# A change to a kernel

A Trainium2 kernel in raw Bass. Each change is traced through the code before it is run; then its result is given, and at the end why.

## The inputs

From the reference program:

~~~python
D_MODEL = 1024
BATCH = 1
SEQ = 256
DEPTH = 1
DEC_BATCH = 8
DEC_SEQ = 8
PAST_LEN = 2048
PAGE_SIZE = 128
HEAD_DIM = 64
N_ATTN_HEADS = 12
D_ATTN = N_ATTN_HEADS * HEAD_DIM
D_CONV = D_MODEL - D_ATTN
CONV_WIDTH = 3
BRANCHES = ((128, 1), (512, 4), (2048, 16))
W_MAX = 2048
Q_BLOCK = 128
NUM_BUCKETS = 32
MAX_DISTANCE = 2048
N_EXPERTS = 32
TOP_K = 4
D_FF = D_MODEL
SWIGLU_LIMIT = 7.0
SWIGLU_ALPHA = 1.702
EXPERT_BLOCK = 128
DEEPNORM_ALPHA = (2 * DEPTH) ** 0.25
DEEPNORM_BETA = (8 * DEPTH) ** -0.25
LN_EPS = 1e-5
RMS_EPS = 1e-6
NEG_INF = -1e30
D_IN = 3 * D_ATTN + 3 * D_CONV
SPLITS = [D_ATTN, 2 * D_ATTN, 3 * D_ATTN, 3 * D_ATTN + D_CONV, 3 * D_ATTN + 2 * D_CONV]
kernel_name = 'hymba_dilated_conv_moe_step'
_drawn_inputs = setup_inputs
def setup_inputs(seed: int = 0) -> dict:
    key = jax.random.key(seed)
    ks = jax.random.split(key, 32)
    f32 = jnp.float32
    def nrm(k, shape, s):
        return s * jax.random.normal(k, shape, f32)
    n_keep = min(W_MAX, PAST_LEN)
    dm = D_MODEL
    return {
        'x_prompt': nrm(ks[0], (BATCH, SEQ, dm), 1.0),
        'x_sample': nrm(ks[1], (DEC_BATCH, DEC_SEQ, dm), 1.0),
        'cache_k': nrm(ks[2], (DEPTH, DEC_BATCH, n_keep, N_ATTN_HEADS, HEAD_DIM), 1.0),
        'cache_v': nrm(ks[3], (DEPTH, DEC_BATCH, n_keep, N_ATTN_HEADS, HEAD_DIM), 1.0),
        'state_conv': nrm(ks[4], (DEPTH, DEC_BATCH, CONV_WIDTH - 1, D_CONV), 1.0),
        'c_prompt': nrm(ks[5], (BATCH, dm), 1.0),
        'c_sample': nrm(ks[6], (DEC_BATCH, dm), 1.0),
        'w_ada': nrm(ks[7], (DEPTH, dm, 6 * dm), 0.2 * dm ** -0.5),
        'b_ada': nrm(ks[8], (DEPTH, 6 * dm), 0.01),
        'w_in': nrm(ks[9], (DEPTH, dm, D_IN), dm ** -0.5),
        'conv_w': nrm(ks[10], (DEPTH, CONV_WIDTH, D_CONV), CONV_WIDTH ** -0.5),
        'norm_attn_g': 1.0 + nrm(ks[11], (DEPTH, D_ATTN), 0.1),
        'norm_conv_g': 1.0 + nrm(ks[12], (DEPTH, D_CONV), 0.1),
        'w_o': nrm(ks[13], (DEPTH, dm, dm), DEEPNORM_BETA * dm ** -0.5),
        'ln1_g': 1.0 + nrm(ks[14], (DEPTH, dm), 0.1),
        'ln1_b': nrm(ks[15], (DEPTH, dm), 0.01),
        'rel_bias': nrm(ks[16], (NUM_BUCKETS, N_ATTN_HEADS), 0.5),
        'router_w': nrm(ks[17], (DEPTH, dm, N_EXPERTS), dm ** -0.5),
        'router_b': nrm(ks[18], (DEPTH, N_EXPERTS), 0.01),
        'w_up': nrm(ks[19], (DEPTH, N_EXPERTS, dm, 2 * D_FF), dm ** -0.5),
        'b_up': nrm(ks[20], (DEPTH, N_EXPERTS, 2 * D_FF), 0.01),
        'w_down': nrm(ks[21], (DEPTH, N_EXPERTS, D_FF, dm), DEEPNORM_BETA * D_FF ** -0.5),
        'b_down': nrm(ks[22], (DEPTH, N_EXPERTS, dm), 0.01),
        'ln2_g': 1.0 + nrm(ks[23], (DEPTH, dm), 0.1),
        'ln2_b': nrm(ks[24], (DEPTH, dm), 0.01),
    }
def setup_inputs(seed=0):
    import zlib
    import numpy as np
    out = dict(_drawn_inputs(seed))
    spreads = {}
    factors = {'router_b': 2.753, 'b_up': 8.0, 'b_down': 8.0, 'ln2_b': 5.71}
    for name, (base, spread) in spreads.items():
        noise = np.random.default_rng([zlib.crc32(name.encode()), seed]).standard_normal(out[name].shape)
        drawn = base * np.exp(spread * noise) if base else spread * noise
        out[name] = __import__('jax').numpy.asarray(drawn.astype(out[name].dtype))
    for name, factor in factors.items():
        out[name] = (out[name] * factor).astype(out[name].dtype)
    return out
~~~

## The kernel

This version passes the check below. Parts that the changes do not touch are left out, as marked.

~~~python
import concourse.bass as bass
from concourse import mybir
from contextlib import ExitStack
D = 1024
KC = D // 128
NE = 32
FF = 1024
HEADS, HD = 12, 64
DA, DC = HEADS * HD, 256
AC, CC = DA // 128, DC // 128
SEQ, NB, NS = 256, 8, 8
NTOK = SEQ + NB * NS
# ... lines 13 to 18 left out
TILES = [(0, 128), (128, 128), (256, 64)]
# ... lines 20 to 23 left out
ROUNDS = 4
ITEMS = ROUNDS * NE
# ... lines 26 to 30 left out
def lay_consts():
    at = 0
    for name, n in (("ident", 128), ("tri", 128), ("iota", 128), ("ones", 128), ("rep_p", 128), ("rep_s", 64)):
# ... lines 34 to 37 left out
class Chain:
    def __init__(self, eng, sem):
        self.eng, self.sem, self.n, self.before, self.off = eng, sem, 0, 0, 0
    def __call__(self, ins):
        ins.then_inc(self.sem, 1)
        self.n += 1
        self.eng.wait_ge(self.sem, self.n + self.off)
# ... lines 45 to 50 left out
        self.before = turns * self.per + self.before
        self.off = self.before
def layer_kernel(nc, t, out, scratch, vectors):
    ctx = ExitStack()
    with ctx:
        def sem(name):
# ... lines 57 to 59 left out
        ps = ctx.enter_context(nc.psum_tensor("ps", [128, 4096], F32))
        def view(at, *dims):
            n = 1
            for d in dims:
                n *= d
            assert at + n <= TOTAL, (at, n)
            v = arena[:, at:at + n]
            if len(dims) == 2:
                v = v.rearrange("p (a b) -> p a b", a=dims[0])
            elif len(dims) == 3:
                v = v.rearrange("p (a b c) -> p a b c", a=dims[0], b=dims[1])
            return v
        def bank(b, a=0, z=512):
            return ps[:, 512 * b + a:512 * b + z]
        W = 0
        up_w = view(W, KC, 2 * FF)
        dn_w = view(W + KC * 2 * FF, KC, D)
# ... lines 77 to 87 left out
        P = 24576
        consts = view(P, NCONST)
        P += NCONST
        ada_sb = view(P, 3, 512)
        P += 1536
        rows_t = view(P, 2, 32); P += 64
        g_attn = view(P, 8); P += 8
        z_last = view(P, 2, 18); P += 36
        z_nat = view(P, DC); P += 256
        rw_sb = view(P, KC, NE); P += 256
        rb_sb = view(P, NE); P += 32
        relb = view(P, 12); P += 12
        bias_sel = view(P, 2, 96); P += 192
# ... lines 101 to 108 stand in the diff
        st = view(P, 96); P += 96
        idx_u = view(P, 8).bitcast(U32); P += 8
        idx_f = view(P, 8); P += 8
        lead = view(P, 8); P += 8
        place = view(P, 128); P += 128
        R1, R2 = P, P + 3072
        R3 = R2 + 3072
        R4 = R3 + 8192
        R5 = R4 + 6144
        R6 = R5 + 1316 + 640
# ... lines 119 to 122 left out
        ones = consts[:, 384:512]
# ... lines 124 to 132 left out
        x1 = view(R1, 3, D)
        mod_p = view(W + 18 * D, 3, D)
        mod_s = view(W + 21 * D, 3, 512)
# ... lines 136 to 139 left out
        u2 = view(R2, 3, D)
        u_t = view(R3, KC, NTOK)
        k_nat = view(R3 + 2560, 3, DA)
        b_rows = view(R3 + 4864, 3, 512)
        c_sb = view(R3 + 6400, D)
        ada_t = view(R3 + 7424, 4, 128)
        c_t = view(R3 + 7936, KC, 32)
        hot_s = view(R3 + 4864, 2, SB)
        log_s = view(R3, SB)
        wo_sb = view(R3, KC, D)
        y_gated = view(R3, 2, 512)
        gate_y = view(R3 + 1024, 512)
        gate_s = view(R3 + 1536, 512)
        acc_s = view(R3 + 2048, 512)
        act_g = view(R3 + 3072, 2, 512)
        act_s = view(R3 + 4096, 2, 512)
        act_l = view(R3 + 5120, 2, 512)
        b_up = view(R3 + 6144, 2 * FF)
        fin_y = view(R3 + 4096, 3, D)
        x_in = view(R4, 3, D)
        sig_c = view(R4 + 3 * D, D)
        rows = view(R4 + 4 * D, DC)
        g_rows = view(R4 + 4 * D + DC, 128)
        q_t = view(R4, AC, NTOK)
        k_t = view(R4 + 1920, AC, NTOK)
        v_nat = view(R4 + 3840, 3, DA)
        sq_a = [view(R2 + 1504, AC, SEQ), view(R4 + 2 * D, AC, 64)]
# ... lines 167 to 173 stand in the diff
        a_t = view(R4 + 1024, 2, 512)
        y_sb = view(R4 + 2048, 2, 512)
        sel = view(R4 + 3072, 3, CAP)
        sel_g = view(R4 + 3456, 3, 4, 64)
        sel_t = view(R4 + 4224, 2, 384)
        z_p = view(R5, 2, SEQ + 2)
        z_s = view(R5 + 516, 2, 80)
        c_gate = view(R5 + 676, 2, NTOK)
        y_c = view(R5 + 1316, 2, NTOK)
        o_t = view(R6, AC, NTOK)
        tab_hot = view(R6, 384)
        tab_log = view(R6 + 384, 384)
        tab_sb = view(R6 + 768, 384)
# ... lines 187 to 192 stand in the diff
        def in_halves(rows):
            return rows.rearrange("q (h j) -> q h j", h=2)
        rank_t = view(R5 + 3 * D + NTOK, 3, ITEMS + 1)
        wada_d = t["w_ada"][0].rearrange("(k p) n -> p k n", p=128)
        win_d = t["w_in"][0].rearrange("(k p) n -> p k n", p=128)
# ... lines 198 to 202 left out
        vec_out, mod_in, mod_late, x_late = sem("vec_out"), sem("mod_in"), sem("mod_late"), sem("x_late")
        ring_in = [sem(f"ring_in{s}") for s in range(SLOTS)]
        rw_in = sem("rw_in")
        ada_used, ada_late, hot_in, k_high_in, v_in, wo_in = map(
            sem, ("ada_used", "ada_late", "hot_in", "k_high_in", "v_in", "wo_in"))
        k_low_in = [sem(f"k_low_in{half}") for half in range(2)]
        up_in = [sem(f"up_in{m}") for m in range(KC // 2)]
        dn_in = [sem(f"dn_in{m}") for m in range(KC // 2)]
        bup_in, bup_used, up_used, dn_used = map(sem, ("bup_in", "bup_used", "up_used", "dn_used"))
        const_in, c_in, rows_in, bada_in, bada_late, x_ready, tabc_in = map(
            sem, ("const_in", "c_in", "rows_in", "bada_in", "bada_late", "x_ready", "tabc_in"))
        zeroed, sig_done, c_ready, ct_done, ct_ready, rows_done, rows_ready = map(
            sem, ("zeroed", "sig_done", "c_ready", "ct_done", "ct_ready", "rows_done", "rows_ready"))
        xt_done, xt_copied, ada_ready, adat_done, u_ready = map(
            sem, ("xt_done", "xt_copied", "ada_ready", "adat_done", "u_ready"))
        tab_done, tab_ready, scr_out, hb_in, pb_done, pb_ready = map(
            sem, ("tab_done", "tab_ready", "scr_out", "hb_in", "pb_done", "pb_ready"))
        proj_done, proj_act, proj_dve = map(sem, ("proj_done", "proj_act", "proj_dve"))
        kn_done, kn_dve, kn_act, zl_ready, zn_done, zn_ready = map(
            sem, ("kn_done", "kn_dve", "kn_act", "zl_ready", "zn_done", "zn_ready"))
        out_kv, out_y = sem("out_kv"), sem("out_y")
        sb_done, sb_ready, bsel_ready = sem("sb_done"), sem("sb_ready"), sem("bsel_ready")
        ps_done, pmax_ready, pexp_ready, pnorm_ready, pt_done, pt_copied, pv_done, po_copied = map(
            sem, ("ps_done", "pmax_ready", "pexp_ready", "pnorm_ready", "pt_done", "pt_copied", "pv_done", "po_copied"))
        qbd_ready, kt_done, kt_dve, kt_act, s_done, s_max, s_exp, st_done, st_act, st_dve = map(
            sem, ("qbd_ready", "kt_done", "kt_dve", "kt_act", "s_done", "s_max", "s_exp", "st_done", "st_act", "st_dve"))
        v_used, sv_done, om_ready, so_done, so_copied = map(
            sem, ("v_used", "sv_done", "om_ready", "so_done", "so_copied"))
        tail_in, sq_ready, og_ready, ss_done, var_ready, sd_ready, wo_done = map(
            sem, ("tail_in", "sq_ready", "og_ready", "ss_done", "var_ready", "sd_ready", "wo_done"))
        u2_ready, u2t_done, u2t_ready, lg_done, neg_ready, ex_ready, masks_ready = map(
            sem, ("u2_ready", "u2t_done", "u2t_ready", "lg_done", "neg_ready", "ex_ready", "masks_ready"))
        rank_done, route_ready, gt_done, ln1_scaled, acc_ready, late_in, ln2_in, cleared, x1_kept, ln1_in, xs_in = map(
            sem, ("rank_done", "route_ready", "gt_done", "ln1_scaled", "acc_ready", "late_in", "ln2_in", "cleared", "x1_kept", "ln1_in", "xs_in"))
        sel_ready, selg_ready, y_ready = sem("sel_ready"), sem("selg_ready"), sem("y_ready")
        g_ready, sig_ready, a_ready, at_done, at_ready = (
            [sem(f"{name}_{v}") for v in "ab"] for name in ("g_ready", "sig_ready", "a_ready", "at_done", "at_ready"))
# ... lines 240 to 245 stand in the diff
        UNITS += [("k", c, DA + 128 * c, "dve") for c in range(AC)]
        UNITS += [("v", (tt, 0), 2 * DA, "act") for tt in range(3)]
        UNITS += [("v", (tt, 1), 2 * DA + 512, "dve") for tt in range(3)]
        UNITS += [("B", c, 3 * DA + 128 * c, "act") for c in range(CC)]
        for c in range(CC):
            UNITS += [("C", c, 3 * DA + DC + 128 * c, "act"), ("h", c, 3 * DA + 2 * DC + 128 * c, "dve")]
        VW = {0: 512, 1: 256}
# ... lines 253 to 258 stand in the diff
        LAG = 4
        KN_AT = {12: 0, 13: 1, 14: 2}
        def copied(u):
            return sum(1 for w in UNITS[:u + 1] if w[3] == UNITS[u][3])
        LATE = next(u for u, w in enumerate(UNITS) if w[0] == "B")
# ... lines 264 to 282 left out
        def _(sp):
            sp.dma_start(consts, t["consts"]).then_inc(const_in, 16)
            for n, what in enumerate(RING):
# ... lines 286 to 288 left out
                if n == 2:
                    for j in range(4):
                        src = t["b_ada"].rearrange("o (m j c) -> j o m c", m=3, j=4)[j]
                        sp.dma_start(b_rows[32 * j:32 * j + 32, 0:1], src[:, 0:1].to_broadcast([32, 1, 512])
# ... lines 293 to 349 left out
            sp.dma_start(ln1[0], t["ln1_g"][0:1, :].to_broadcast([128, D])).then_inc(ln1_in, 16)
            sp.wait_ge(vec_out, 64)
            sp.wait_ge(s_done, NB)
            sp.dma_start(ln1[1], t["ln1_b"][0:1, :].to_broadcast([128, D])).then_inc(ln1_in, 16)
# ... lines 354 to 383 left out
            sp.wait_ge(route_ready, 1)
            items = sp.value_load(flag_i[0:1, 0:1], min_val=NE, max_val=ITEMS)
# ... lines 386 to 405 left out
        def _(pool):
# ... lines 407 to 430 left out
            for h in range(2):
                pool.dma_start(y_sb[64 * h:64 * h + NE, 0, :], t["b_down"][0][:, 512 * h:512 * h + 512]).then_inc(late_in, 16)
# ... lines 433 to 446 left out
            for a, name in enumerate(("ln2_g", "ln2_b")):
                pool.dma_start(ln2[a], t[name][0:1, :].to_broadcast([128, D])).then_inc(ln2_in, 16)
                for p in range(2):
                    pool.dma_start(in_halves(ln2_s[a][64 * p:64 * p + 64]),
                                   part_of(t[name][0:1, :].to_broadcast([64, D]), p)).then_inc(ln2_in, 16)
        @block.scalar
        def _(act):
# ... lines 454 to 472 left out
            for j in range(4):
                src = t["b_ada"].rearrange("o (m j c) -> j o m c", m=3, j=4)[j]
                act.dma_start(b_rows[32 * j:32 * j + 32, 1:3], src[:, 1:3].to_broadcast([32, 2, 512])).then_inc(bada_late, 16)
            def act_keys(tt):
                n = TILES[tt][1]
                act.wait_ge(kn_done, tt + 1)
                nc.scalar.copy(k_nat[0:n, tt, 512:DA], bank(7)[0:n, 0:256]).then_inc(kn_act, 1)
            def act_unit(u):
# ... lines 481 to 485 left out
                elif kind == "C":
                    ins = nc.scalar.copy(c_gate[:, c, :], src[:, 0:NTOK])
                elif kind == "B":
                    ins = nc.scalar.copy(y_c[:, c, :], src[:, 0:NTOK])
                elif c[0] == 2:
                    for part in range(2):
                        ins = nc.scalar.copy(v_nat[0:64, 2, 256 * part:256 * part + 256], src[64 * part:64 * part + 64, 0:256])
                else:
                    n = TILES[c[0]][1]
                    ins = nc.scalar.copy(v_nat[0:n, c[0], 0:512], src[0:n, 0:512])
# ... lines 496 to 502 left out
            def act_turned(kt, b, chunks=(1, 3, 5)):
                for c in chunks:
                    w = 512 if kt < 2 else 256
                    act.wait_ge(kt_done, b * 18 + kt * AC + c + 1)
                    nc.scalar.copy(kt_sb[:, c, 512 * kt:512 * kt + w], bank(key_bank(kt * AC + c), 0, w)).then_inc(kt_act, 1)
            def act_first_turned(n):
# ... lines 509 to 511 left out
                nc.scalar.copy(kt_sb[:, c, 512 * kt:512 * kt + w], bank(first_key_bank(n), 0, w)).then_inc(kt_act, 1)
            for s in range(HEADS + LAG + 1):
                if s < HEADS:
                    act.wait_ge(pmax_ready, s + 1)
                    for q, (a, z) in enumerate(((0, 128), (128, 384))):
                        ins = nc.scalar.activation(p_soft[:, s % 3, a:z], p_soft[:, s % 3, a:z], ACT.Exp,
                                                   bias=st[:, 4 * (s % 2) + 2 + q:4 * (s % 2) + 3 + q],
                                                   accum_out=st[:, 8 + 2 * (s % 2) + q:9 + 2 * (s % 2) + q])
                    ins.then_inc(pexp_ready, 1)
                if 2 <= s <= HEADS + 1:
# ... lines 522 to 525 left out
                    nc.scalar.copy(p_turn[:, h % 2, :], bank(2 + h % 2, 0, 384)).then_inc(pt_copied, 1)
                if s > LAG and s < HEADS + LAG and (s - LAG) % 2 == 1:
                    c = (s - LAG) // 2
                    act.wait_ge(pv_done, s - LAG + 1)
                    nc.scalar.copy(o_t[:, c, 0:SEQ], bank(4 + c % 2, 0, SEQ)).then_inc(po_copied, 1)
# ... lines 531 to 536 left out
            def act_norm(g):
                act.wait_ge(var_ready, 2 * g + 1)
                nc.scalar.activation(norm_rep[g], norm_rep[g], ACT.Sqrt).then_inc(sd_ready, 1)
            def act_batch(b, more):
                act.wait_ge(s_max, b + 2)
                nc.scalar.activation(prob[0:96, :], prob[0:96, :], ACT.Exp, bias=st[0:96, 14:15],
# ... lines 543 to 548 left out
                nc.scalar.copy(pt_sb[:, 0:5, :], bank(5, 0, 480).rearrange("p (a b) -> p a b", a=5)).then_inc(st_act, 1)
            act_norm(0)
            with act.Fori(0, NB - 1) as b:
                act_batch(b, True)
            act_batch(NB - 1, False)
            def act_root(tt):
# ... lines 555 to 583 stand in the diff
            nc.scalar.copy(sel_t[64:64 + NE, 0, 0:NTOK], bank(6, 0, NTOK)[0:NE]).then_inc(selt_ready, 1)
            act.wait_ge(late_in, 32)
            act.sem_inc(y_ready, 1)
            with act.Fori(0, items) as i:
                now_b = act.value_load(flag_i[0:1, bass.ds(i + 1, 1)], min_val=0, max_val=1)
                next_b = act.value_load(flag_i[0:1, bass.ds(i + 2, 1)], min_val=0, max_val=1)
# ... lines 590 to 594 left out
                def turned(v):
                    act.wait_ge(at_done[v], i + 1)
                    w = 256 if v else 512
                    nc.scalar.copy(a_t[:, v, 0:w], bank(2 * v, 0, w)).then_inc(at_ready[v], 1)
# ... lines 599 to 603 left out
                with act.If(next_b > 0):
                    gathered(2, i + 2)
                with act.Else():
                    gathered(1, i + 2)
                turned(0)
                with act.If(now_b > 0):
                    turned(1)
# ... lines 611 to 615 left out
                with act.If(now_b > 0):
                    output_free()
                    for j in range(4):
                        at = 64 * (j // 2)
                        nc.scalar.copy(y_sb[at:at + EXTRA, 1, 256 * (j % 2):256 * (j % 2) + 256],
                                       bank(2, 0, 256)[32 * j:32 * j + EXTRA])
                    nc.scalar.copy(y_sb[:, 0, :], bank(3)).then_inc(y_ready, 1)
                    act.wait_ge(selt_done, i + 2)
                    nc.scalar.copy(sel_t[:, 0, 0:320], bank(4, 0, 320))
                    nc.scalar.copy(sel_t[:, 1, 0:320], bank(5, 0, 320)).then_inc(selt_ready, 1)
                with act.Else():
                    output_free()
                    nc.scalar.copy(y_sb[:, 0, :], bank(3)).then_inc(y_ready, 1)
                    act.wait_ge(selt_done, i + 2)
                    nc.scalar.copy(sel_t[:, 0, 0:320], bank(4, 0, 320)).then_inc(selt_ready, 1)
            nc.scalar.activation(st[0:1, 95:96], ones[0:1, 0:1], ACT.Sqrt)
# ... lines 632 to 636 left out
        def _(dve):
# ... lines 638 to 658 left out
            v_.tensor_tensor(ada_sb[:, 0, :], bank(ADA_BANK[0]), b_rows[:, 0, :], ALU.add).then_inc(ada_ready, 1)
# ... lines 660 to 869 left out
            def modulate(tt):
                w, mv, mod = width(tt), 50 + 4 * tt, mod_p if tt < 2 else mod_s
                V(v_.scalar_tensor_tensor(u2[:, tt, 0:w], mix[:, tt % 2, 0:w], st[:, mv + 2:mv + 3], mod[:, 1, :],
                                          ALU.mult, ALU.add))
                dve.sem_inc(u2_ready, 1)
            def keep_part(x, gain, bias, mean, root):
                V(v_.scalar_tensor_tensor(x, x, mean, gain, ALU.subtract, ALU.mult))
                V(v_.scalar_tensor_tensor(x, x, root, bias, ALU.mult, ALU.add))
# ... lines 878 to 888 left out
            def residual(tt):
                residual_sums(tt)
                residual_norm(tt)
                modulate(tt)
            def dve_batch(b, first, more):
                dve.wait_ge(s_done, b + 1)
                at = b * -NS + SB - 64
                v_.scalar_tensor_tensor(prob[0:96, NCACHE:NCACHE + 64], ps[0:96, NCACHE:NCACHE + 64], 1.0,
                                        s_bias[0:96, bass.ds(at, 64)], ALU.mult, ALU.add)
                V(v_.tensor_tensor_reduce(prob[0:96, 0:NCACHE], ps[0:96, 0:NCACHE], s_bias[0:96, 0:NCACHE], 1.0, -3e38,
                                          ALU.add, ALU.max, st[0:96, 12:13]))
# ... lines 900 to 902 left out
                if more and not first:
                    queries(bass.ds(b * NS + SEQ + NS, NS))
                if not first:
# ... lines 906 to 908 left out
                if not first:
# ... lines 910 to 913 left out
                if first:
# ... lines 915 to 920 left out
                V(v_.reciprocal(st[0:96, 17:18], st[0:96, 15:16]))
# ... lines 922 to 941 left out
            dve.wait_ge(so_copied, NB)
            dve.wait_ge(po_copied, AC)
            dve.wait_ge(out_kv, 96)
            squares(1)
# ... lines 946 to 968 stand in the diff
                    ins = v_.scalar_tensor_tensor(rank_t[a:a + n, tt, 0:NE], rank_ps[0:n], 1.0, mask_t[0:n, tt, :],
                                                  ALU.add, ALU.mult)
                V(ins)
            def later_rounds(tt):
                rk = rank_t[:, tt, :]
# ... lines 974 to 987 stand in the diff
                for tt in range(2):
                    v_.tensor_scalar(sel[:, tt, :], place[:, 0:CAP], rank_t[:, tt, bass.ds(i, 1)], None, ALU.is_equal)
                for p in range(2):
                    a, z = 64 * p, 64 * p + 64
# ... lines 992 to 994 left out
            def choose_gated(i):
                for tt, (_, n) in enumerate(TILES):
                    ins = v_.tensor_scalar(
                        sel_g[0:n, tt].rearrange("p (v d) s -> p v d s", v=2),
                        place[0:n, :].rearrange("p (v s) -> p v s", v=2).unsqueeze(2).to_broadcast([n, 2, 2, 64]),
                        rank_t[0:n, tt, bass.ds(i, 1)], gate_t[0:n, tt, bass.ds(i, 1)], ALU.is_equal, ALU.mult)
                ins.then_inc(selg_ready, 1)
            def add_back(tt, banks):
                if tt == 2:
                    both = ps[:, 512 * banks[0]:512 * banks[0] + 1024].rearrange("p (h n) -> p h n", h=2)
                    return v_.tensor_tensor(in_halves(acc_s), in_halves(acc_s), both[:, :, 0:256], ALU.add)
                for h in range(2):
                    rows = x1[:, tt, 512 * h:512 * h + 512]
                    ins = v_.tensor_tensor(rows, rows, bank(banks[h]), ALU.add)
                return ins
            def gate_output(blocks, turn_no):
                dve.wait_ge(y_ready, turn_no)
                for v in range(blocks):
# ... lines 1013 to 1019 stand in the diff
                v_.tensor_scalar(flag_f[0:1, 1 + NE * r:1 + NE * r + NE], cnt[0:1, :], float(CAP * r + MAIN) + 0.5, None, ALU.is_gt)
            V(v_.tensor_scalar(st[0:1, 45:46], st[0:1, 44:45], CAP + 0.5, float(NE), ALU.is_gt, ALU.mult))
            for r in range(2, ROUNDS):
                V(v_.tensor_scalar(st[0:1, 46:47], st[0:1, 44:45], CAP * r + 0.5, float(NE), ALU.is_gt, ALU.mult))
# ... lines 1024 to 1039 stand in the diff
            dve.sem_inc(x1_kept, 1)
            dve.wait_ge(acc_ready, 1)
            dve.wait_ge(gate_in, 32)
            gate_output(1, 1)
            items = dve.value_load(flag_i[0:1, 0:1], min_val=NE, max_val=ITEMS)
            with dve.Fori(0, items) as i:
                V.enter(i, 4)
                now_b = dve.value_load(flag_i[0:1, bass.ds(i + 1, 1)], min_val=0, max_val=1)
                next_b = dve.value_load(flag_i[0:1, bass.ds(i + 2, 1)], min_val=0, max_val=1)
                dve.wait_ge(ga_done, i + 1)
# ... lines 1050 to 1052 left out
                def swiglu(v):
# ... lines 1054 to 1057 left out
                    V(v_.scalar_tensor_tensor(l, l, 1.0, g, ALU.add, ALU.mult))
# ... lines 1059 to 1070 left out
                with dve.If(next_b > 0):
                    gathered_turned(2, i + 2)
                with dve.Else():
                    dve.sem_inc(extra_copied, 1)
                    gathered_turned(1, i + 2)
# ... lines 1076 to 1082 left out
            V.leave(items)
# ... lines 1084 to 1087 left out
            def last_norm(tt, x, y):
# ... lines 1089 to 1091 left out
                V(v_.reciprocal(st[:, q + 16:q + 17], st[:, q + 15:q + 16]))
                V(v_.scalar_tensor_tensor(y, x, st[:, q + 12:q + 13], gb[0], ALU.subtract, ALU.mult))
                V(v_.scalar_tensor_tensor(y, y, st[:, q + 16:q + 17], gb[1], ALU.mult, ALU.add))
                dve.sem_inc(y_done, 1)
            def last_sums(tt, x):
# ... lines 1097 to 1106 left out
                v_.tensor_scalar(st[:, q + 14:q + 15], st[:, q + 13:q + 14], LN_EPS, None, ALU.add).then_inc(var_ready, 1)
            dve.wait_ge(ln2_in, 96)
            dve.wait_ge(sc_done, items * 3 + 1)
            last_sums(0, totals[0])
            last_norm(0, totals[0], fin_y[:, 0, :])
            dve.wait_ge(sc_done, items * 3 + 2)
            last_sums(1, totals[1])
            dve.wait_ge(gate_s_in, 256)
            dve.wait_ge(sc_done, items * 3 + 3)
# ... lines 1116 to 1121 left out
        def _(pe):
            mm = nc.tensor.matmul
            def turn(o, i, n):
                return nc.tensor.transpose(o, i, ident[0:n, 0:n])
# ... lines 1126 to 1133 left out
            turn(bank(6, 64, 72), g_rows[0:8, :], 8).then_inc(rows_done, 1)
# ... lines 1135 to 1183 left out
            for n in range(4, len(RING)):
# ... lines 1185 to 1189 left out
                for u in [u for u, unit in enumerate(UNITS[:LATE]) if block_lo <= unit[2] < block_lo + 512]:
# ... lines 1191 to 1196 left out
                    if kind == "k":
# ... lines 1198 to 1201 left out
                        mm(bank(6 + c % 2), anti, hb[:, 2 * c:2 * c + 2, :], start=True, stop=True).then_inc(pb_done, 1)
# ... lines 1203 to 1254 left out
            for s in range(HEADS + LAG + 1):
                if s < HEADS:
# ... lines 1257 to 1261 left out
                    mm(bank(s % 2, 128, 384), q[:, 128:256], k[:, 0:256], start=True, stop=True).then_inc(ps_done, 1)
                if LAG <= s < HEADS + LAG:
# ... lines 1264 to 1273 left out
                    mm(o[:, 128:256], vv[:, 1], pt[:, 256:384], start=False, stop=True).then_inc(pv_done, 1)
# ... lines 1275 to 1317 left out
            def heads_apart(b):
                pe.wait_ge(om_ready, b + 1)
                for r in range(2):
                    ins = mm(bank(7, 352 + 24 * r, 376 + 24 * r), o_mask[0:96, 128 * r:128 * r + 128],
                             query_sum[0:96].rearrange("p a b -> p (a b)"), start=True, stop=True)
                ins.then_inc(so_done, 1)
            def output(tt, h, cs):
                a, n = TILES[tt]
                for c in cs:
                    lhs = o_t[:, c, a:a + n] if c < AC else y_c[:, c - AC, a:a + n]
                    ins = mm(bank(2 * tt + h)[0:n], lhs, wo_sb[:, c, 512 * h:512 * h + 512],
                             start=c == 0, stop=c == KC - 1)
                return ins
            def output_sample():
                a, n = TILES[2]
                for c in range(KC):
                    lhs = o_t[:, c, a:a + n] if c < AC else y_c[:, c - AC, a:a + n]
                    for p in range(2):
                        ins = mm(bank(4)[64 * p:64 * p + 64], lhs, part_of(wo_sb[:, c, :], p),
                                 start=c == 0, stop=c == KC - 1)
                ins.then_inc(wo_done, 1)
            def pe_batch(b, first, more):
# ... lines 1340 to 1347 left out
                if not first:
# ... lines 1349 to 1356 left out
                if not first:
# ... lines 1358 to 1361 left out
                if not first:
# ... lines 1363 to 1367 left out
                for j in range(KB + 1):
                    o = bank(5, 96 * j, 96 * j + 96) if j < 5 else (
                        bank(6, 96 * j - 480, 96 * j - 384) if j < KB else bank(7, 256, 352)[0:64])
                    ins = turn(o, prob[0:96, 128 * j:min(128 * j + 128, NCACHE + 64)], 96)
                    if j in (4, KB - 1, KB):
                        ins.then_inc(st_done, 1)
            def values(b):
# ... lines 1375 to 1377 left out
                for j in range(KB + 1):
                    for g in range(3):
                        n = 128 if j < KB else 64
                        rhs = v_sb[:, j, 256 * g:256 * g + 256] if j < KB else v_nat[0:64, 2, 256 * g:256 * g + 256]
                        ins = mm(bank(7, 0, 256)[32 * g:32 * g + 32], pt_sb[0:n, j, 32 * g:32 * g + 32], rhs,
# ... lines 1383 to 1387 left out
            with pe.Fori(1, NB - 1) as b:
                pe_batch(b, False, True)
            pe_batch(NB - 1, False, False)
            output(0, 1, range(KC)).then_inc(wo_done, 1)
# ... lines 1392 to 1411 stand in the diff
            sums_of_squares(1)
            output(1, 1, range(2, KC)).then_inc(wo_done, 1)
# ... lines 1414 to 1421 stand in the diff
                rank_ps = bank(3, NE * tt, NE * tt + NE) if tt < 2 else bank(2, 0, NE)
                for s in parts:
                    m = TILES[s][1]
                    ins = mm(rank_ps[0:n], tri[0:m, 0:n] if s == tt else ones[0:m, 0:n],
                             mask_t[0:m, s, :], start=s == 0, stop=s == tt)
                return ins
            pe.wait_ge(masks_ready, 1)
            ranks(0, (0,))
            ranks(1, (0, 1)).then_inc(rank_done, 1)
# ... lines 1431 to 1437 stand in the diff
            ranks(2, (2,))
            counts(2).then_inc(rank_done, 1)
            def turn_gates():
# ... lines 1441 to 1447 stand in the diff
                           start=tt == 0, stop=False)
                for p in range(2):
# ... lines 1450 to 1455 stand in the diff
                            mm(bank(5, 0, 256)[32 * j:32 * j + 32], sel[:, tt, MAIN:CAP],
                               u2[:, tt, 256 * j:256 * j + 256], start=tt == 0, stop=False, tile_position=(0, 32 * j))
                    for j in range(4):
                        h, p = j // 2, j % 2
# ... lines 1460 to 1470 stand in the diff
                    for part in range(2):
                        for h in range(2):
                            ins = mm(bank(banks[h], 0, 256)[64 * part:64 * part + 64], sel_t[64 * h:64 * h + 64, v, 256:320],
                                     y_sb[64 * h:64 * h + 64, v, 256 * part:256 * part + 256],
                                     start=first and v == 0, stop=v == blocks - 1)
                return ins
            def scatter(tt, banks, blocks, first=True):
                for v in range(blocks):
                    for h in range(2):
                        ins = mm(bank(banks[h]), sel_t[64 * h:64 * h + 64, v, 128 * tt:128 * tt + 128],
                                 y_gated[64 * h:64 * h + 64, v, :], start=first and v == 0, stop=v == blocks - 1)
                return ins
            def kept_rows(tt, banks):
                for h in range(2):
                    mm(bank(banks[h]), ident, x1[:, tt, 512 * h:512 * h + 512], start=True, stop=False)
            def kept_rows_sample(banks):
                for h in range(2):
                    for part in range(2):
                        mm(bank(banks[h], 0, 256)[64 * part:64 * part + 64], ident[:, 64 * part:64 * part + 64],
                           acc_s[:, 256 * h:256 * h + 256], start=True, stop=False)
            def last_rows(blocks):
                scatter(0, (0, 1), blocks, first=False).then_inc(sc_done, 1)
                kept_rows(1, (6, 7))
                scatter(1, (6, 7), blocks, first=False).then_inc(sc_done, 1)
                kept_rows_sample((2, 3))
                scatter_sample((2, 3), blocks, first=False).then_inc(sc_done, 1)
# ... lines 1497 to 1510 stand in the diff
                pe.wait_ge(bup_in, i * 32 + 32)
                def up_bias(v):
                    for part in range(2):
                        for h in range(2):
                            row = b_up[0:1, FF * part + 512 * h:FF * part + 512 * h + 512]
                            if v:
                                at = 64 * part + 32 * h
                                ins = mm(bank(2)[at:at + 32], ones[0:1, 0:32], row, start=True, stop=False,
                                         tile_position=(0, at))
                            else:
                                row = b_up[64 * part:64 * part + 1, FF * part + 512 * h:FF * part + 512 * h + 512]
                                ins = mm(bank(part)[64 * h:64 * h + 64], ones[64 * part:64 * part + 1, 0:64], row,
                                         start=True, stop=False)
                    return ins
                def up_main(k):
                    at = 128 * (k % 4) + 64 * (k // 4)
                    for part in range(2):
                        for h in range(2):
                            ins = mm(bank(part)[64 * h:64 * h + 64], xe_t[:, 0, at:at + 64],
# ... lines 1530 to 1532 left out
                def up_extra(k):
                    at = 128 * (k % 2) + 32 * (k // 2)
                    for part in range(2):
                        for h in range(2):
                            col = 64 * part + 32 * h
                            ins = mm(bank(2)[col:col + 32], xe_t[:, 1, at:at + 32],
# ... lines 1539 to 1541 left out
                def up(blocks):
                    if blocks == 2:
                        pe.wait_ge(y_ready, i + 1)
                    for v in range(blocks):
                        ins = up_bias(v)
                    ins.then_inc(bup_used, 1)
                    for k4 in range(0, KC, 4):
                        for k in range(k4, k4 + 4):
# ... lines 1550 to 1552 left out
                            if blocks == 1:
                                ins.then_inc(up_used, 1)
                        if blocks == 2:
# ... lines 1556 to 1561 left out
                next_b = pe.value_load(flag_i[0:1, bass.ds(i + 2, 1)], min_val=0, max_val=1)
                pe.wait_ge(sel_ready, i + 2)
                pe.wait_ge(selt_ready, i + 1)
                with pe.If(next_b < 1):
                    gather(1)
                with pe.Else():
                    gather(2)
                def turn_act(v):
                    p = 64 if v else 128
                    for c in range(4):
                        ins = turn(bank(2 * v, p * c, p * c + p), act_g[0:p, v, 128 * c:128 * c + 128], p)
                    ins.then_inc(at_done[v], 1)
                def add_up(tt, blocks):
                    scatter(tt, ((6, 7), (4, 5))[tt], blocks).then_inc(sc_done, 1)
# ... lines 1576 to 1626 left out
                def add_last(blocks):
                    scatter_sample((6, 7), blocks).then_inc(sc_done, 1)
                pe.wait_ge(extra_copied, i + 2)
# ... lines 1630 to 1649 left out
            pe.wait_ge(xe_ready, items + 1)
            kept_rows(0, (0, 1))
            pe.wait_ge(selt_ready, items + 1)
            pe.wait_ge(yg_ready, items + 1)
            pe.wait_ge(y_ready, items + 1)
            pe.wait_ge(sc_added, items * 3 + 1)
# ... lines 1656 to 1659 left out
def norm_sums(V, v_, x, split, st, mv, var_ready):
# ... lines 1661 to 1669 left out
    v_.tensor_scalar(st[:, 35:36], st[:, mv + 1:mv + 2], LN_EPS, None, ALU.add).then_inc(var_ready, 1)
# ... lines 1671 to 1738 left out
~~~

## The check

Each version is built for the chip and then run in the instruction-level simulator with its race detector on. The run must end, and the outputs must be finite and agree with the reference within bounds. A version can fail by a data race, a semaphore race, a deadlock, NaN or inf, wrong values, a read of memory that it has not written, or a refusal by the build. The simulator fills memory that was never written with NaN and refuses most reads of bytes that still belong to an earlier tile.

## Change 1, to the kernel above

~~~diff
--- before.py
+++ after.py
@@ -101,8 +101,6 @@
         log_sel = view(P, 96); P += 96
         gate_t = view(P, 3, ITEMS + 1); P += 3 * (ITEMS + 1)
         mask_t = view(P, 3, NE); P += 96
-        lg = view(P, NE); P += NE
-        ex = view(P, NE); P += NE
         flag_f = z_nat[:, 0:ITEMS + 2]
         flag_i = view(P, ITEMS + 2).bitcast(I32); P += ITEMS + 2
         cnt = view(P, NE); P += NE
@@ -167,7 +165,7 @@
         sq_c = [view(R5, CC, SEQ), view(R4 + 2 * D + 384, CC, 64)]
         norm_rep = [view(R5 + CC * SEQ, 2, SEQ), view(R4 + 2 * D + 512, 2, 64)]
         mix = view(R4, 2, D)
-        u2_t = view(R4 + 3 * D, KC, 128)
+        u2_t = [view(R4 + 3 * D, KC, 128), view(R3 + 3 * D, KC, 128)]
         ln1 = [view(R5, D), view(W + 16 * D, D)]
         xe_t = view(R4, 2, 512)
         xe_nat = view(R4 + 4992, 2, 512)
@@ -187,6 +185,8 @@
         anti = view(R6 + 1152, 128)
         ln2 = [view(R5, D), view(R5 + D, D)]
         sel_s = view(R2 + 2560, 2, CAP)
+        lg = view(R5 + 2 * D, 3, NE)
+        ex = view(R5 + 2 * D + 3 * NE, 3, NE)
         ln2_s = [view(R1 + 2560, 512), view(R3 + 2560, 512)]
         def part_of(rows, p):
             return rows.rearrange("q (h c) -> q h c", h=2)[:, :, 256 * p:256 * p + 256]
@@ -240,6 +240,7 @@
         ga_done, xn_ready, gathered_turned_done, xe_ready, selt_done, selt_ready, sc_done, sc_added = map(
             sem, ("ga_done", "xn_ready", "gathered_turned_done", "xe_ready", "selt_done", "selt_ready", "sc_done", "sc_added"))
         y_done, extra_copied = sem("y_done"), sem("extra_copied")
+        main_done, main_copied, main_turned = map(sem, ("main_done", "main_copied", "main_turned"))
         y_cleared, gate_in, gate_s_in, yg_ready = map(sem, ("y_cleared", "gate_in", "gate_s_in", "yg_ready"))
         ch_v, ch_end = sem("vector_chain"), sem("vector_chain_at_the_end")
         UNITS = [("q", c, 128 * c, "act") for c in range(AC)]
@@ -253,6 +254,7 @@
         PB = 4
         ADA_BANK = (0, 4, 5)
         LOGITS = (5, 0, 4)
+        TURNED = (6, 2, 6)
         RING = [("ada", 0, kp) for kp in range(4)] + [("win", 0), ("win", 1), ("win", 2)]
         RING += [("ada", 1, 0), ("ada", 1, 1), ("ada", 1, 2), ("win", 3), ("ada", 1, 3), ("ada", 2, 0), ("ada", 2, 1),
                  ("win", 4), ("ada", 2, 2), ("ada", 2, 3), ("win", 5)]
@@ -555,29 +557,36 @@
                 act.wait_ge(var_ready, (2, 4, 5)[tt])
                 nc.scalar.activation(st[:, 36:37], st[:, 35:36], ACT.Sqrt).then_inc(sd_ready, 1)
             def act_turn(tt):
+                if tt == 2:
+                    act.wait_ge(lg_done, 1)
                 for h in range(2 if tt < 2 else 1):
                     act.wait_ge(u2t_done, 2 * tt + h + 1)
-                    nc.scalar.copy(u2_t[:, 4 * h:4 * h + 4, :],
-                                   bank(6 + h).rearrange("p (a b) -> p a b", a=4)).then_inc(u2t_ready, 1)
+                    nc.scalar.copy(u2_t[tt % 2][:, 4 * h:4 * h + 4, :],
+                                   bank(TURNED[tt] + h).rearrange("p (a b) -> p a b", a=4)).then_inc(u2t_ready, 1)
             def act_exp(tt):
                 n = TILES[tt][1]
                 act.wait_ge(neg_ready, tt + 1)
-                nc.scalar.activation(ex[0:n, :], lg[0:n, :], ACT.Exp, bias=st[0:n, 40:41]).then_inc(ex_ready, 1)
-            for step, tt in ((act_root, 0), (act_norm, 1), (act_root, 1), (act_turn, 0), (act_root, 2), (act_turn, 1),
-                             (act_exp, 0), (act_turn, 2), (act_exp, 1), (act_exp, 2)):
+                nc.scalar.activation(ex[0:n, tt, :], lg[0:n, tt, :], ACT.Exp, bias=st[0:n, 70 + tt:71 + tt]).then_inc(ex_ready, 1)
+            for step, tt in ((act_root, 0), (act_norm, 1), (act_root, 1), (act_turn, 0), (act_turn, 1), (act_root, 2),
+                             (act_turn, 2), (act_exp, 0), (act_exp, 1), (act_exp, 2)):
                 step(tt)
             act.wait_ge(u2_ready, 3)
             nc.scalar.mul(ln1[1], ln1[1], ALPHA).then_inc(ln1_scaled, 1)
-            act.wait_ge(route_ready, 1)
-            items = act.value_load(flag_i[0:1, 0:1], min_val=NE, max_val=ITEMS)
+            def gathered_block(v):
+                w = 256 if v else 512
+                return nc.scalar.copy(xe_nat[:, v, 0:w].rearrange("p (m k q) -> p m k q", k=2, q=128),
+                                      bank(4 + v, 0, w).rearrange("p (m q k) -> p m k q", k=2, q=128))
             def gathered(blocks, turn_no):
                 act.wait_ge(ga_done, turn_no)
                 for v in reversed(range(blocks)):
-                    w = 256 if v else 512
-                    ins = nc.scalar.copy(xe_nat[:, v, 0:w].rearrange("p (m k q) -> p m k q", k=2, q=128),
-                                         bank(4 + v, 0, w).rearrange("p (m q k) -> p m k q", k=2, q=128))
+                    ins = gathered_block(v)
                 ins.then_inc(xn_ready, 1)
-            gathered(2, 1)
+            act.wait_ge(main_done, 1)
+            gathered_block(0).then_inc(main_copied, 1)
+            act.wait_ge(ga_done, 1)
+            gathered_block(1).then_inc(xn_ready, 1)
+            act.wait_ge(route_ready, 1)
+            items = act.value_load(flag_i[0:1, 0:1], min_val=NE, max_val=ITEMS)
             act.wait_ge(gt_done, 1)
             act.wait_ge(cleared, 1)
             nc.scalar.copy(sel_t[0:NE, 0, 0:NTOK], bank(6, 0, NTOK)[0:NE])
@@ -946,23 +955,25 @@
             mean_squares(1)
             inverse_roots(1)
             scale(1)
-            def route(tt):
+            def choose_experts(tt):
                 n = TILES[tt][1]
                 dve.wait_ge(lg_done, tt + 1)
-                V(v_.tensor_copy(lg[0:n, :], bank(LOGITS[tt], 0, NE)[0:n]))
-                V(v_.max(lead[0:n, :], lg[0:n, :]))
-                v_.tensor_scalar(st[0:n, 40:41], lead[0:n, 0:1], -1.0, None, ALU.mult).then_inc(neg_ready, 1)
-                V(v_.max_index(idx_u[0:n, :], lead[0:n, :], lg[0:n, :]))
+                V(v_.tensor_copy(lg[0:n, tt, :], bank(LOGITS[tt], 0, NE)[0:n]))
+                V(v_.max(lead[0:n, :], lg[0:n, tt, :]))
+                v_.tensor_scalar(st[0:n, 70 + tt:71 + tt], lead[0:n, 0:1], -1.0, None, ALU.mult).then_inc(neg_ready, 1)
+                V(v_.max_index(idx_u[0:n, :], lead[0:n, :], lg[0:n, tt, :]))
                 V(v_.tensor_copy(idx_f[0:n, :], idx_u[0:n, :]))
                 mk = mask_t[0:n, tt, :]
                 V(v_.tensor_scalar(mk, iota[0:n, 0:NE], idx_f[0:n, 0:1], None, ALU.is_equal))
                 for j in range(1, 4):
                     V(v_.scalar_tensor_tensor(mk, iota[0:n, 0:NE], idx_f[0:n, j:j + 1], mk, ALU.is_equal, ALU.add))
+            def weigh_experts(tt):
+                n, e, total = TILES[tt][1], ex[0:TILES[tt][1], tt, :], st[0:TILES[tt][1], 73 + tt:74 + tt]
                 dve.wait_ge(ex_ready, tt + 1)
-                V(v_.tensor_tensor_reduce(ex[0:n, :], ex[0:n, :], mk, 1.0, 0.0, ALU.mult, ALU.add, st[0:n, 41:42]))
-                V(v_.reciprocal(st[0:n, 41:42], st[0:n, 41:42]))
+                V(v_.tensor_tensor_reduce(e, e, mask_t[0:n, tt, :], 1.0, 0.0, ALU.mult, ALU.add, total))
+                V(v_.reciprocal(total, total))
                 V(v_.tensor_scalar(gate_t[0:n, tt, 0:ITEMS].rearrange("p (r e) -> p r e", r=ROUNDS),
-                                   ex[0:n, :].unsqueeze(1).to_broadcast([n, ROUNDS, NE]), st[0:n, 41:42], None, ALU.mult))
+                                   e.unsqueeze(1).to_broadcast([n, ROUNDS, NE]), total, None, ALU.mult))
             def ranks(tt):
                 n, rank_ps = TILES[tt][1], bank(3, NE * tt, NE * tt + NE) if tt < 2 else bank(2, 0, NE)
                 for a in range(0, 128, n):
@@ -974,14 +985,17 @@
                 for r in range(1, ROUNDS):
                     v_.tensor_scalar(rk[:, NE * r:NE * r + NE], rk[:, 0:NE], -float(CAP) * r, None, ALU.add)
                 V(v_.memset(rk[:, ITEMS:ITEMS + 1], 0.0))
-            for step, tt in ((residual, 1), (residual, 2), (route, 0), (route, 1)):
-                step(tt)
+            residual(1)
+            residual(2)
+            choose_experts(0)
+            choose_experts(1)
             dve.sem_inc(masks_ready, 1)
-            route(2)
+            choose_experts(2)
             dve.sem_inc(masks_ready, 1)
             dve.wait_ge(rank_done, 1)
             ranks(0)
             ranks(1)
+            weigh_experts(0)
             dve.wait_ge(rank_done, 2)
             ranks(2)
             def choose_rows(i):
@@ -1013,7 +1027,7 @@
                     ins = v_.scalar_tensor_tensor(y_gated[:, v, :], gate_y, 1.0, y_sb[:, v, :], ALU.add, ALU.mult)
                 ins.then_inc(yg_ready, 1)
             choose_rows(0)
-            V(v_.tensor_copy(cnt[0:1, :], bank(1)[0:1, 0:NE]))
+            V(v_.tensor_copy(cnt[0:1, :], bank(6)[0:1, 0:NE]))
             V(v_.tensor_reduce(st[0:1, 44:45], cnt[0:1, :], AX.X, ALU.max))
             V(v_.memset(flag_f[0:1, :], 0.0))
             for r in range(ROUNDS):
@@ -1024,16 +1038,21 @@
                 V(v_.tensor_tensor(st[0:1, 45:46], st[0:1, 45:46], st[0:1, 46:47], ALU.add))
             V(v_.tensor_scalar(flag_f[0:1, 0:1], st[0:1, 45:46], float(NE), None, ALU.add))
             V(v_.tensor_copy(flag_i[0:1, :], flag_f[0:1, :]))
+            weigh_experts(1)
+            weigh_experts(2)
             dve.sem_inc(sc_added, 1)
             dve.sem_inc(route_ready, 1)
-            for tt in range(3):
-                later_rounds(tt)
             def gathered_turned(blocks, turn_no):
                 dve.wait_ge(gathered_turned_done, turn_no)
                 if blocks == 2:
                     v_.tensor_copy(xe_t[:, 1, 0:256], bank(3, 0, 256)).then_inc(extra_copied, 1)
                 v_.tensor_copy(xe_t[:, 0, :], bank(1)).then_inc(xe_ready, 1)
-            gathered_turned(2, 1)
+            dve.wait_ge(main_turned, 1)
+            v_.tensor_copy(xe_t[:, 0, :], bank(1)).then_inc(xe_ready, 1)
+            dve.wait_ge(gathered_turned_done, 1)
+            v_.tensor_copy(xe_t[:, 1, 0:256], bank(3, 0, 256)).then_inc(extra_copied, 1)
+            for tt in range(3):
+                later_rounds(tt)
             dve.wait_ge(ln1_scaled, 1)
             for tt in range(3):
                 keep_rows(tt)
@@ -1392,20 +1411,21 @@
             values(NB - 1)
             output(1, 0, range(KC))
             heads_apart(NB - 1)
-            def router(tt):
-                n = TILES[tt][1]
+            def router_turn(tt):
                 pe.wait_ge(u2_ready, tt + 1)
                 for h in range(2 if tt < 2 else 1):
                     for c in range(4):
-                        ins = turn(bank(6 + h, 128 * c, 128 * c + 128),
+                        ins = turn(bank(TURNED[tt] + h, 128 * c, 128 * c + 128),
                                    u2[:, tt, 128 * (4 * h + c):128 * (4 * h + c) + 128], 128)
                     ins.then_inc(u2t_done, 1)
+            def router(tt):
+                n, turned = TILES[tt][1], u2_t[tt % 2]
                 pe.wait_ge(u2t_ready, min(2 * tt + 2, 5))
                 pe.wait_ge(rw_in, 32)
                 lg_ps = bank(LOGITS[tt], 0, NE)[0:n]
                 for k in range(KC):
                     h, p, j = k // 4, k // 2 % 2, k % 2
-                    lhs = u2_t[:, k, :] if tt < 2 else u2_t[:, 2 * h + j, 64 * p:64 * p + 64]
+                    lhs = turned[:, k, :] if tt < 2 else turned[:, 2 * h + j, 64 * p:64 * p + 64]
                     mm(lg_ps, lhs, rw_sb[:, k, :], start=k == 0, stop=False)
                 mm(lg_ps, ones[0:1, 0:n], rb_sb[0:1, :], start=False, stop=True).then_inc(lg_done, 1)
             output(1, 1, range(2))
@@ -1414,8 +1434,11 @@
             pe.wait_ge(og_ready, 2)
             output_sample()
             pe.wait_ge(var_ready, 3)
+            router_turn(0)
+            router_turn(1)
             router(0)
             router(1)
+            router_turn(2)
             router(2)
             def ranks(tt, parts):
                 n = TILES[tt][1]
@@ -1431,7 +1454,7 @@
             ranks(2, (0, 1))
             def counts(s):
                 m = TILES[s][1]
-                return mm(bank(1, 0, NE), ones[0:m, :], mask_t[0:m, s, :], start=s == 0, stop=s == 2)
+                return mm(bank(6, 0, NE), ones[0:m, :], mask_t[0:m, s, :], start=s == 0, stop=s == 2)
             counts(0)
             counts(1)
             pe.wait_ge(masks_ready, 2)
@@ -1441,7 +1464,7 @@
                 for tt, (a, n) in enumerate(TILES):
                     ins = turn(bank(6, a, a + n)[0:NE], gate_t[0:n, tt, 0:NE], n)
                 ins.then_inc(gt_done, 1)
-            def gather(blocks):
+            def gather(blocks, first=False):
                 for tt in range(2):
                     for h in range(2):
                         mm(bank(4)[64 * h:64 * h + 64], sel[:, tt, 0:MAIN], u2[:, tt, 512 * h:512 * h + 512],
@@ -1450,6 +1473,8 @@
                     for h in range(2):
                         ins = mm(bank(4, 256 * p, 256 * p + 256)[64 * h:64 * h + 64], sel_s[:, p, 0:MAIN],
                                  u2[:, 2, 256 * h:256 * h + 256], start=False, stop=p == 1)
+                if first:
+                    ins.then_inc(main_done, 1)
                 if blocks == 2:
                     for tt in range(2):
                         for j in range(4):
@@ -1460,11 +1485,14 @@
                         ins = mm(bank(5, 0, 256)[32 * j:32 * j + 32], sel_s[:, p, MAIN:CAP],
                                  u2[:, 2, 256 * h:256 * h + 256], start=False, stop=True, tile_position=(0, 32 * j))
                 ins.then_inc(ga_done, 1)
+            def turn_block(v):
+                for c in range(2 if v else 4):
+                    ins = turn(bank(1 + 2 * v, 128 * c, 128 * c + 128), xe_nat[:, v, 128 * c:128 * c + 128], 128)
+                return ins
             def turn_gathered(blocks, turn_no):
                 pe.wait_ge(xn_ready, turn_no)
                 for v in reversed(range(blocks)):
-                    for c in range(2 if v else 4):
-                        ins = turn(bank(1 + 2 * v, 128 * c, 128 * c + 128), xe_nat[:, v, 128 * c:128 * c + 128], 128)
+                    ins = turn_block(v)
                 ins.then_inc(gathered_turned_done, 1)
             def scatter_sample(banks, blocks, first=True):
                 for v in range(blocks):
@@ -1497,14 +1525,18 @@
             pe.sem_inc(selt_done, 1)
             pe.wait_ge(u2_ready, 3)
             pe.wait_ge(sel_ready, 1)
-            gather(2)
+            gather(2, first=True)
+            pe.wait_ge(main_copied, 1)
+            turn_block(0).then_inc(main_turned, 1)
+            pe.wait_ge(xn_ready, 1)
+            turn_block(1).then_inc(gathered_turned_done, 1)
             pe.wait_ge(route_ready, 1)
             items = pe.value_load(flag_i[0:1, 0:1], min_val=NE, max_val=ITEMS)
             last_reg, now_reg = pe.alloc_register("last_b"), pe.alloc_register("now_b")
             pe.reg_mov(now_reg, pe.value_load(flag_i[0:1, 1:2], min_val=0, max_val=1))
             pe.reg_mov(last_reg, 0)
-            turn_gathered(2, 1)
             turn_gates()
+            pe.wait_ge(extra_copied, 1)
             with pe.Fori(0, items) as i:
                 last_b, now_b = pe.snap(last_reg, min_val=0, max_val=1), pe.snap(now_reg, min_val=0, max_val=1)
                 pe.wait_ge(xe_ready, i + 1)
~~~

### Trace

1. Hunks in order.
- `lg` and `ex` leave the P area, so R1 to R6 move down 64 words.
- `u2_t` becomes two buffers; the new one is at R3+3072..4096.
- `lg`, `ex` become [3, NE] at R5+2048..2144 and R5+2144..2240.
- New semaphores are `main_done`, `main_copied`, `main_turned`; new table `TURNED = (6, 2, 6)`.
- ACT: `act_turn` uses `TURNED` and waits `lg_done` 1 for tt=2; `act_exp` uses `st` 70..72; steps are reordered; the first gather is split and `route_ready` is awaited later.
- DVE: `route` splits into `choose_experts` and `weigh_experts` (`st` 73..75); counts come from bank 6; `later_rounds` moves after the first xe copies.
- PE: `router_turn` is separated from `router`; counts go to bank 6; `gather(first=True)`, `turn_block` and a wait on `extra_copied` 1 are added.

2. Does the new `u2_t[1]` overwrite live data? `wo_sb = view(R3, KC, D)` spans R3..R3+8192, so chunk 3 (R3+3072..4096) is exactly the new buffer. ACT writes it after `u2t_done` 3 and 4. Those come from `router_turn(1)`, which PE issues after `output(1, 1, ...)` and `output_sample()`. The Trainium skill's TensorE page says matmuls start and complete in program order, so the weight reads are over. `k_nat` lay there before `wo_sb`. Later users: `act_g` R3+3072..4096 is written in the item loop, after all router reads. `acc_s` ends at 2560, `ln2_s[1]` at 3072, and `fin_y` starts at 4096. Printed accesses are ordered; several Pool lines are left out.

3. Do `lg` and `ex` overlap something live? `ln2` ends at R5+2048, exactly where `lg` starts. `y_c` ends at R5+1956. `o_t` at R6=R5+1956 covers R5+1956..3876, so both lie in `o_t` chunk 0. The first write is DVE's `tensor_copy(lg[0:n, tt, :], ...)` after `lg_done` 1, which PE increments after its last `o_t` read. `ex` is written after `neg_ready`, later still. `rank_t` starts at R5+3392, clear of both. Views in the left-out lines cannot be judged.

4. Step order on ACT: root 0, norm 1, root 1, turn 0, turn 1, root 2, turn 2. Can `act_turn(1)` ahead of `act_root(2)` deadlock? Turn 1 needs `u2t_done` 3 and 4, from `router_turn(1)`, needing `u2_ready` 2. DVE gives that at the end of `residual(1)`, which needs only root 1. `residual(2)` then waits for root 2, which follows turn 1. `act_turn(2)` needs `lg_done` 1, from `router(0)`, needing `u2t_ready` 2 (turn 0), and `u2t_done` 5 from `router_turn(2)`, after `router(1)` with `u2t_ready` 4. The chain goes forward only.

5. Banks of the turns. tt=0 writes 6 and 7. tt=1 writes 2 and 3, where `output(1, h)` left its result; DVE's residual reads that before `u2_ready` 2, which `router_turn(1)` awaits. tt=2 writes bank 6 after `router(1)` waited `u2t_ready` 4, so ACT's reads of bank 6 are complete. ACT may read 2 and 3 while PE writes bank 5 in `router(0)`; the banks differ. Logits for tt=2 go to bank 4 after `u2_ready` 3, when the sample projection there has been read.

6. Reuse of `u2_t[0]` for tt=2: ACT waits `lg_done` 1, so `router(0)` has read it. `router(2)` waits `u2t_ready` min(6,5)=5. Three groups of 2, 2, 1 increments agree. `turned[:, 2 * h + j, ...]` touches chunks 0..3 only, all written by the one h=0 copy.

7. Rank and count banks. `ranks(0)` and `ranks(1)` write bank 3, `ranks(2)` bank 2; PE has already waited `u2t_ready` 4, so ACT is done with both. Counts write bank 6 after `router(2)` waited `u2t_ready` 5. Does the start flag destroy an open group? Bank 6 has only the count group, opened at s=0 and closed at s=2; `ranks(2)` is the only group open in bank 2. DVE reads bank 3 for ranks while PE works in 2 and 6.

8. DVE reads counts at `bank(6)[0:1, 0:NE]` after `rank_done` 2. The next writer of bank 6 is `turn_gates()`, after PE waits `route_ready` 1, which DVE increments after the count read. Bank 1 is free for the early `turn_block(0)`: its former `output(0, 1)` content was consumed before `u2_ready` 1.

9. Softmax split. `act_exp(tt)` reads `lg[:, tt]` and `st[70+tt]`; neither is overwritten for another tt. `lead` is rewritten by tt+1 while the negation has no V wait, but both are on the in-order DVE and V instructions between them are waited on. `weigh_experts(tt)` waits `ex_ready` tt+1 and uses `mask_t`, unchanged since choice. `st` columns 73..75 are distinct from 70..72 and from 50..61; uses in left-out lines are unseen. All three weights are written before `route_ready`, hence before `turn_gates`.

10. First gather. PE finishes bank 4 and increments `main_done` 1; ACT copies bank 4 to `xe_nat[:, 0]` while PE fills bank 5. PE waits `main_copied` 1 and turns to bank 1. ACT waits `ga_done` 1, copies bank 5, increments `xn_ready` 1; PE turns to bank 3 and increments `gathered_turned_done` 1. DVE reads bank 1 after `main_turned`, bank 3 after `gathered_turned_done`. Is the early write of `xe_nat` (R4+4992..6016) over `v_nat` safe? DVE waited `out_kv` 96 long before `sel_ready`, and PE's value matmuls are earlier on its queue.

11. `xe_ready` now rises before the extra block is copied. Does PE read `xe_t[:, 1]` too early? PE has `pe.wait_ge(extra_copied, 1)` before the loop, which also protects bank 3. In trip 0 it waits `xe_ready` 1 and later `extra_copied` 2; DVE increments the latter once per trip in either branch, so 1+i+1 holds at i=0, at i=16 and at the last trip. `xn_ready` and `gathered_turned_done` enter at 1, as the loop's `i + 2` turns require.

12. Could the split start deadlock? PE waits ACT's `main_copied`; ACT has already passed its exps and `u2_ready` 3. DVE increments `route_ready` before it waits `main_turned`, and ACT waits `route_ready` only after its copies. No cycle. `later_rounds` still precedes the DVE loop, where ranks of items 32 and up are first used; `choose_rows(0)` needs only round 0. In the loop PE's gather rewrites banks 4 and 5 after `main_copied` and `xn_ready` 1.

13. Legality: PSUM copies are on ACT and DVE, PE writes PSUM only, and transposes are 128 wide as before. The used part of the arena shrinks by 64 words.

14. Every printed edge closes. The riskiest new access is the DVE's early `xe_ready` with the extra block outstanding, closed by `pe.wait_ge(extra_copied, 1)`; next is `u2_t[1]` over `wo_sb`, closed by the in-order PE before `u2t_done`. The residual risk is a left-out view or `st` column sharing the new places. The forecast is a pass.

Verdict before the run: it passes the check (chance of passing: 85 in 100).

### Result

The version passed the check. It also gave the right result on a Trainium2 chip.

## Why change 1 passed

A near version failed with a data race:

~~~text
PsumBankConflict: PSUM bank conflict (core 0): PE WRITE(ps) and the earlier DVE READ(ps) both use PSUM bank 1, partitions 0-31, and nothing orders them: the earlier instruction is DVE instruction #490 and engine PE is only synchronized with DVE instructions through #489.
Prior Instruction I-1538 : DVE TensorCopy out=[dt.float32@arena_set+28381:[[53200, 1], [1, 32]]] in=[dt.float32@ps_set+512:[[4096, 1], [1, 32]]]  update:S[vector_chain]++1
[cut]
~~~

From that version to this one:

~~~diff
--- before.py
+++ after.py
@@ -1028,5 +1028,5 @@
                 ins.then_inc(yg_ready, 1)
             choose_rows(0)
-            V(v_.tensor_copy(cnt[0:1, :], bank(1)[0:1, 0:NE]))
+            V(v_.tensor_copy(cnt[0:1, :], bank(6)[0:1, 0:NE]))
             V(v_.tensor_reduce(st[0:1, 44:45], cnt[0:1, :], AX.X, ALU.max))
             V(v_.memset(flag_f[0:1, :], 0.0))
@@ -1455,5 +1455,5 @@
             def counts(s):
                 m = TILES[s][1]
-                return mm(bank(1, 0, NE), ones[0:m, :], mask_t[0:m, s, :], start=s == 0, stop=s == 2)
+                return mm(bank(6, 0, NE), ones[0:m, :], mask_t[0:m, s, :], start=s == 0, stop=s == 2)
             counts(0)
             counts(1)
~~~

The easiest place to break is the count row. The change issues `turn_block(0).then_inc(main_turned, 1)`, which writes bank 1, before PE reaches `pe.wait_ge(route_ready, 1)`. By then PE has waited for `sel_ready` 1 and `main_copied` 1. Neither covers the DVE copy into `cnt`, which follows `choose_rows(0)`.

In the near version that copy read `bank(1)[0:1, 0:NE]`. The message names it as DVE #490, with PE synchronized only through #489, likely the end of `choose_rows(0)`. The other side is a PE write to bank 1, likely the first transpose of `turn_block(0)`.

Here `counts` writes `bank(6, 0, NE)` and DVE reads `bank(6)[0:1, 0:NE]`. The next printed PE write to bank 6 is `turn_gates()`, after the `route_ready` wait, and DVE increments that semaphore after the chained copy. The earlier kernel could keep counts in bank 1 because `turn_gathered(2, 1)` also stood behind that wait.

The deciding rule is the PSUM page's: a TensorE write and a VectorE read of one bank and quadrant must be ordered. The message applies it. Bank 6 is free for the counts because `router(2)` waits for `u2t_ready` 5, after ACT's last copy from it.

The trace in hindsight. The forecast was right. Step 8 decided it: the bank 6 count read is closed by `route_ready` before `turn_gates()`. It also checked bank 1 for the early turn, but only against the old `output(0, 1)` result, and did not say that counts left in bank 1 would race. Step 14 ranked other accesses as riskier.

Steps 5 and 8 rest partly on left-out residual lines for when the projection banks were read; steps 2, 3 and 9 leave open unseen Pool lines, views and `st` columns. The simulator run reports no conflict there, and the chip run gave the right result; neither shows the unseen lines themselves.

To carry over. When PE work is moved ahead of a semaphore wait, list every PSUM bank it writes and find the last read of each bank by another engine. Check that a wait still ahead of the moved work covers that read, not merely an earlier instruction on the reading engine.
